# Reordering the seven-product block multiply in the FFN down projection: product and fold order, a fourth PSUM bank, and earlier weight splits

A Trainium2 kernel in raw Bass, reviewed for correctness before it was run.

## The reference

~~~python
import jax, jax.numpy as jnp
from jax import lax
import numpy as np
D_MODEL = 2048
BATCH = 1
SEQ = 256
DEPTH = 1
CHUNK = 64
EPS = 1e-6
RET_HEADS = 8
RET_QK_DIM = D_MODEL // 16
RET_V_DIM = D_MODEL // 8
RET_QK_WIDTH = RET_HEADS * RET_QK_DIM
RET_V_WIDTH = RET_HEADS * RET_V_DIM
ROPE_BASE = 10000.0
ATT_HEAD_DIM = 64
ATT_Q_HEADS = D_MODEL // ATT_HEAD_DIM
ATT_KV_HEADS = ATT_Q_HEADS // 8
ATT_Q_WIDTH = ATT_Q_HEADS * ATT_HEAD_DIM
ATT_KV_WIDTH = ATT_KV_HEADS * ATT_HEAD_DIM
ATT_WINDOW = 128
WIN_CHUNKS = ATT_WINDOW // CHUNK
SPLITS = (RET_QK_WIDTH, RET_QK_WIDTH, RET_V_WIDTH, RET_V_WIDTH, ATT_Q_WIDTH, ATT_KV_WIDTH, ATT_KV_WIDTH)
IN_WIDTH = sum(SPLITS)
N_BRANCHES = 2
D_FF = 4 * D_MODEL
kernel_name = "hybrid_retention_swa_sink_gated_block"
def rms_norm(x, g):
    xf = x.astype(jnp.float32)
    y = xf * lax.rsqrt(jnp.mean(xf * xf, axis=-1, keepdims=True) + EPS)
    return (y * g.astype(jnp.float32)).astype(x.dtype)
def rotary(t, pos):
    half = t.shape[-1] // 2
    inv = ROPE_BASE ** (-jnp.arange(half, dtype=jnp.float32) / half)
    ang = pos[:, None] * inv[None, :]
    cos = jnp.cos(ang)[None, :, None, :]
    sin = jnp.sin(ang)[None, :, None, :]
    tf = t.astype(jnp.float32)
    t1, t2 = tf[..., :half], tf[..., half:]
    return jnp.concatenate([t1 * cos - t2 * sin, t1 * sin + t2 * cos], axis=-1)
def retention_chunkwise(q, k, v):
    b, s, h, dk = q.shape
    dv = v.shape[-1]
    nc = s // CHUNK
    log_gamma = jnp.log1p(-jnp.exp2(-5.0 - jnp.arange(h, dtype=jnp.float32)))
    qc = q.astype(jnp.float32).reshape(b, nc, CHUNK, h, dk)
    kc = (k.astype(jnp.float32) * dk ** -0.5).reshape(b, nc, CHUNK, h, dk)
    vc = v.astype(jnp.float32).reshape(b, nc, CHUNK, h, dv)
    pos = jnp.arange(CHUNK, dtype=jnp.float32)
    intra_decay = jnp.exp(log_gamma[:, None, None] * jnp.abs(pos[:, None] - pos[None, :]))
    scores = jnp.einsum('bnihd,bnjhd->bnhij', qc, kc) * intra_decay
    intra = jnp.einsum('bnhij,bnjhe->bnihe', scores, vc)
    k_decay = jnp.exp(log_gamma[:, None] * (CHUNK - 1 - pos)[None, :])
    kv = jnp.einsum('bnjhd,hj,bnjhe->nbhde', kc, k_decay, vc)
    chunk_decay = jnp.exp(log_gamma * CHUNK)[:, None, None]
    def step(state, kv_n):
        return state * chunk_decay + kv_n, state
    init = jnp.zeros((b, h, dk, dv), jnp.float32)
    _, states = lax.scan(step, init, kv)
    q_decay = jnp.exp(log_gamma[:, None] * (pos + 1.0)[None, :])
    inter = jnp.einsum('bnihd,hi,nbhde->bnihe', qc, q_decay, states)
    return (intra + inter).reshape(b, s, h, dv)
def sliding_window_gqa_sinks(q, k, v, sinks):
    b, s, hq, dh = q.shape
    hkv = k.shape[2]
    g = hq // hkv
    nc = s // CHUNK
    prev = WIN_CHUNKS - 1
    qc = q.reshape(b, nc, CHUNK, hkv, g, dh)
    def windows(t):
        tp = jnp.pad(t.reshape(b, nc, CHUNK, hkv, dh), ((0, 0), (prev, 0), (0, 0), (0, 0), (0, 0)))
        return jnp.concatenate([tp[:, i:i + nc] for i in range(WIN_CHUNKS)], axis=2)
    kw, vw = windows(k), windows(v)
    logits = jnp.einsum('bnqhgd,bnkhd->bhgnqk', qc, kw).astype(jnp.float32) * (dh ** -0.5)
    key_chunk = jnp.arange(nc)[:, None] - prev + jnp.arange(WIN_CHUNKS * CHUNK)[None, :] // CHUNK
    valid = (key_chunk >= 0)[:, None, :]
    logits = jnp.where(valid, logits, -jnp.inf)
    sink = sinks.astype(jnp.float32).reshape(hkv, g)[None, :, :, None, None, None]
    m = jnp.maximum(jnp.max(logits, axis=-1, keepdims=True), sink)
    p = jnp.exp(logits - m)
    p = p / (jnp.sum(p, axis=-1, keepdims=True) + jnp.exp(sink - m))
    out = jnp.einsum('bhgnqk,bnkhd->bnqhgd', p.astype(v.dtype), vw)
    return out.reshape(b, s, hq * dh)
def setup_inputs(seed: int = 0) -> dict:
    key = jax.random.key(seed)
    ks = jax.random.split(key, 14)
    f32 = jnp.float32
    def w(k, shape, fan_in):
        return jax.random.normal(k, shape, f32) * (fan_in ** -0.5)
    def gain(k, shape):
        return 1.0 + 0.02 * jax.random.normal(k, shape, f32)
    return {
        "x": jax.random.normal(ks[0], (BATCH, SEQ, D_MODEL), f32),
        "norm_mix_g": gain(ks[1], (DEPTH, D_MODEL)),
        "w_in": w(ks[2], (DEPTH, D_MODEL, IN_WIDTH), D_MODEL),
        "ret_norm_g": gain(ks[3], (DEPTH, RET_V_WIDTH)),
        "attn_sinks": 0.5 * jax.random.normal(ks[4], (DEPTH, ATT_Q_HEADS), f32),
        "w_ret_branch": w(ks[5], (DEPTH, RET_V_WIDTH, D_MODEL), RET_V_WIDTH),
        "w_attn_branch": w(ks[6], (DEPTH, ATT_Q_WIDTH, D_MODEL), ATT_Q_WIDTH),
        "w_gate": w(ks[7], (DEPTH, D_MODEL, N_BRANCHES * D_MODEL), D_MODEL),
        "w_out": w(ks[8], (DEPTH, D_MODEL, D_MODEL), D_MODEL),
        "norm_ffn_g": gain(ks[9], (DEPTH, D_MODEL)),
        "w_up": w(ks[10], (DEPTH, D_MODEL, D_FF), D_MODEL),
        "w_down": w(ks[11], (DEPTH, D_FF, D_MODEL), D_FF),
        "norm_final_g": gain(ks[12], (D_MODEL,)),
    }
def reference(x, norm_mix_g, w_in, ret_norm_g, attn_sinks, w_ret_branch, w_attn_branch,
              w_gate, w_out, norm_ffn_g, w_up, w_down, norm_final_g):
    b, s, _ = x.shape
    pos = jnp.arange(s, dtype=jnp.float32)
    offsets = np.cumsum(SPLITS)[:-1].tolist()
    for l in range(DEPTH):
        h = rms_norm(x, norm_mix_g[l])
        proj = jnp.einsum('bsd,de->bse', h, w_in[l])
        rq, rk, rv, rg, aq, ak, av = jnp.split(proj, offsets, axis=-1)
        rq = rotary(rq.reshape(b, s, RET_HEADS, RET_QK_DIM), pos)
        rk = rotary(rk.reshape(b, s, RET_HEADS, RET_QK_DIM), pos)
        ret = retention_chunkwise(rq, rk, rv.reshape(b, s, RET_HEADS, RET_V_DIM))
        ret = ret * lax.rsqrt(jnp.mean(ret * ret, axis=-1, keepdims=True) + EPS)
        ret = ret.reshape(b, s, RET_V_WIDTH) * ret_norm_g[l].astype(jnp.float32)
        ret = (jax.nn.silu(rg.astype(jnp.float32)) * ret).astype(x.dtype)
        y_ret = jnp.einsum('bse,ed->bsd', ret, w_ret_branch[l])
        att = sliding_window_gqa_sinks(aq.reshape(b, s, ATT_Q_HEADS, ATT_HEAD_DIM),
                                       ak.reshape(b, s, ATT_KV_HEADS, ATT_HEAD_DIM),
                                       av.reshape(b, s, ATT_KV_HEADS, ATT_HEAD_DIM),
                                       attn_sinks[l])
        y_att = jnp.einsum('bse,ed->bsd', att, w_attn_branch[l])
        gates = jax.nn.sigmoid(jnp.einsum('bsd,de->bse', h, w_gate[l]).astype(jnp.float32))
        g_ret, g_att = jnp.split(gates, N_BRANCHES, axis=-1)
        merged = (g_ret * y_ret.astype(jnp.float32) + g_att * y_att.astype(jnp.float32)).astype(x.dtype)
        x = x + jnp.einsum('bsd,de->bse', merged, w_out[l])
        h2 = rms_norm(x, norm_ffn_g[l])
        u = jnp.square(jax.nn.relu(jnp.einsum('bsd,df->bsf', h2, w_up[l])))
        x = x + jnp.einsum('bsf,fd->bsd', u, w_down[l])
    return rms_norm(x, norm_final_g)
_drawn_inputs = setup_inputs
def setup_inputs(seed=0):
    import zlib
    import numpy as np
    out = dict(_drawn_inputs(seed))
    spreads = {}
    factors = {'norm_mix_g': 3.837,
     'ret_norm_g': 22.49,
     'attn_sinks': 195.07,
     'norm_ffn_g': 11.478,
     'norm_final_g': 24.535}
    for name, (base, spread) in spreads.items():
        noise = np.random.default_rng([zlib.crc32(name.encode()), seed]).standard_normal(out[name].shape)
        drawn = base * np.exp(spread * noise) if base else spread * noise
        out[name] = __import__('jax').numpy.asarray(drawn.astype(out[name].dtype))
    for name, factor in factors.items():
        out[name] = (out[name] * factor).astype(out[name].dtype)
    return out
~~~

## The kernel before

This version passed the check below.

Parts that the change does not touch are left out, as marked.

~~~python
import concourse.bass as bass
from concourse import mybir
from contextlib import ExitStack
import numpy as np
P = 128
D = 2048
S = 256
TILES = S // P
COLS = 512
KCH = D // P
UNITS = 8
UCH = KCH // UNITS
SQ = 32
LOADS = 4
GROUPS = D // COLS
GCH = COLS // P
EPS = 1e-6
CHUNK = 64
NCHUNK = S // CHUNK
PAIRS = NCHUNK // 2
RET_HEADS = 8
RET_QK = D // 16
RET_V = D // 8
ATT_D = 64
KV_HEADS = 4
RET_COLS = S + (S - P)
ATT_SCALE = ATT_D ** -0.5
OFF_RQK = 0
OFF_RV = 2 * RET_HEADS * RET_QK
OFF_RG = OFF_RV + D
OFF_AQ = OFF_RG + D
OFF_AKV = OFF_AQ + D
SMALL = P + 2 * TILES * (RET_QK // 2) + 4 * KCH
KEYS = [(0, CHUNK, 0), (0, 2 * CHUNK, 0), (CHUNK, 2 * CHUNK, 1), (2 * CHUNK, 2 * CHUNK, 2)]
class Block:
    def __init__(self, first, step=0, j=0, shift=0, ends=UNITS - 1):
# ... lines 37 to 43 left out
        self.second = first == 1 and not later(j)
    def unit(self, u):
        return self.number * UNITS + (self.shift + u + 1)
    def done(self):
        return self.unit(self.ends)
    def raw_at(self, u):
# ... lines 50 to 58 left out
    def part(self, u):
        return self.number * UNITS + (self.shift + u - 1)
    def low(self, u):
        return self.part(u)
def later(n):
# ... lines 64 to 74 left out
        self.before, self.base, self.here = self.total, j * per + (self.total - first * per), 0
    def leave_loop(self, turns, per):
        assert self.here == per, (self.here, per)
        self.total = self.before + turns * per
        self.base, self.here = self.total, 0
LAST = 68
FFN = 37
B6 = 37
SUMS, MIXED, PRODUCTS = 3, 4, 3
BOUNDARY_FOLDS, LATE_FOLDS = 5, 7
BOUNDARY = (2, 3, 3)
LATE = {0:(0,1,3)}
EVERY = True
AGAIN = any(c == GROUPS - 2 for _, _, c in LATE.values())
GROUPS_OF_QUARTER = EVERY + len(LATE)
FOLDS_OF_QUARTER = BOUNDARY_FOLDS * EVERY + LATE_FOLDS * len(LATE)
MIXES_OF_QUARTER = 1 + AGAIN
TURNS_OF_QUARTER = GROUPS + AGAIN
class Group:
    def __init__(self, entries, at, n, folds_before, mixed, pair, standing):
        self.entries, self.at, self.n, self.folds_before, self.mixed = entries, at, n, folds_before, mixed
        (self.j, self.k, c), self.standing = pair, standing
        self.c = c
        self.upper, self.lower = slice(c * GCH, c * GCH + UCH), slice(c * GCH + UCH, c * GCH + GCH)
    def sums(self, m):
        return self.n * (SUMS + 1) + m
    def halves(self, m):
        return self.n * SUMS + m
    def products(self, m):
        return self.n * PRODUCTS + m
    def folds(self, m):
        return self.folds_before + m
class Quarter:
    def __init__(self, q, first, last):
# ... lines 109 to 112 left out
        for i in range(GROUPS):
            hosted = i in LATE and not first
            E = Block(B6 + i, 8, q, before)
# ... lines 116 to 138 left out
        self.boundary = Group(self.J, at, q * GROUPS_OF_QUARTER, q * FOLDS_OF_QUARTER,
                              q * MIXES_OF_QUARTER + 1, BOUNDARY, True) if standing else None
    def of_down(self, left_out, standing):
        return [UNITS - n - (UCH if standing and c in BOUNDARY[:2] else 0) for c, n in enumerate(left_out)]
    def end(self, left_out, standing):
        units = self.of_down(left_out, standing)
        return -left_out[0] - left_out[1] + units[2] + (4 if standing else 0) - UNITS, units[3] - 1
    def turn(self, q, i):
        return q * TURNS_OF_QUARTER + i
ACT_COLS, DVE_COLS = 768, 640
WARM_UP = 10
OWN_STAGE1, OWN_STAGE2, OWN_STAGE3, OWN_STAGE4 = 12, 1, 1, 1
def build(nc, x, x_t, w_in, w_ret, w_att, w_gate, w_out, w_up, w_down, g_fin,
          small_c, decay_c, out):
    f32, f32r = mybir.dt.float32, mybir.dt.float32r
    ALU, ACT, AX = mybir.AluOpType, mybir.ActivationFunctionType, mybir.AxisListType
    ds = bass.ds
    ctx = ExitStack()
    with ctx:
# ... lines 158 to 164 left out
        def sem(name):
            return ctx.enter_context(nc.semaphore(name))
        K = 1024
# ... lines 168 to 236 left out
        acc = [ctx.enter_context(nc.psum_tensor(f"acc{i}", [P, TILES, COLS], f32)) for i in range(2)]
        banks = ctx.enter_context(nc.psum_tensor("banks", [P, PAIRS, 2, 4, P], f32))
        tps, pts = banks[:, 0].rearrange("p e b n -> p (e b n)").rearrange("p (m n) -> p m n", n=S), banks[:, 1]
        flat = "p a b -> p (a b)"
        rs_ps = [pts[:, 1].rearrange(flat), pts[:, 0].rearrange(flat)]
        score = [banks[:, pair] for pair in range(PAIRS)]
        attended = banks[:].rearrange("p a e b n -> p (a e) (b n)").rearrange("p c (h x q) -> p h x c q", h=2, q=CHUNK)
        out_ps = tps.rearrange("p (i t) e -> p i t e", t=TILES)
        chain, second, third = rs_ps[1], rs_ps[0], banks[:, 0, 0].rearrange(flat)
        raw_full = [sem(f"raw_full{s}") for s in range(LOADS)]
        hi_ready, lo_ready, unit_done = sem("hi_ready"), sem("lo_ready"), sem("unit_done")
        evacuated = [sem("evacuated0"), sem("evacuated1")]
        xt_full = [sem(f"xt_full{u}") for u in range(UNITS)]
        first_full, second_full = sem("first_full"), sem("second_full")
        even_full = [sem(f"even_full{s}") for s in range(1, LOADS)]
        second_hi, second_lo = sem("second_hi"), sem("second_lo")
        xt_gained, xt_hi = sem("xt_gained"), sem("xt_hi")
        half_hi, half_lo = sem("half_hi"), sem("half_lo")
        warm = sem("warm")
# ... lines 256 to 286 left out
        T_K, T_Q = 0, 1
# ... lines 288 to 297 left out
        QUADS = P // SQ
        parking = nc.dram_tensor("parking", (GROUPS, P, TILES * COLS), f32, kind="Internal").ap()
# ... lines 300 to 319 left out
        def unpaired(bank):
            return bank.rearrange("p (n b) -> p b n", b=2)
        def unpaired_tiles(banks):
            return banks.rearrange("p t (n b) -> p t b n", b=2)
        def by_half(cols):
# ... lines 325 to 329 left out
        def _(sp):
            def load(B, src, s):
# ... lines 332 to 335 left out
                elif not B.very_first:
                    sp.wait_ge(lo_ready, B.number * UNITS + (B.shift + 2 * s - UNITS))
                at = B.slot(2 * s)
                sp.dma_start(raw[:, GCH * at:GCH * (at + 1), :],
# ... lines 340 to 355 left out
            for at in (slice(0, gmix_at.start), slice(gmix_at.stop, SMALL)):
                sp.dma_start(small[:, at], small_c[:, at]).then_inc(const_full, 16)
            sp.wait_ge(unit_done, 1)
            load_block(Block(1), w_in, OFF_AQ)
            load_block(Block(2), w_in, OFF_RQK)
# ... lines 361 to 416 left out
            def stage6(q, first, last=False):
                Q = Quarter(q, first, last)
# ... lines 419 to 449 left out
        def _(pe):
# ... lines 451 to 539 left out
            def stage1(j, first):
                A, R = Block(B1, 2, j), Block(B1 + 1, 2, j)
# ... lines 542 to 572 left out
            def stage3(j, first):
                V, G = Block(B3, 2, j), Block(B3 + 1, 2, j)
# ... lines 575 to 627 left out
            def stage6(q, first, last=False):
                Q = Quarter(q, first, last)
# ... lines 630 to 667 left out
                else:
                    gemm(Q.K, tb_hi, tb_lo, 0, Q.units[3])
            def product(bank, left, right, start=False, stop=False, alone=True):
                (a_hi, a_lo), (w_hi, w_lo) = left, right
                for kk in range(UCH):
# ... lines 673 to 677 left out
            def seven_products(G, J=None, K=None):
                E, u = G.entries, G.at
                upper, lower = G.upper, G.lower
                mixed_hi, mixed_lo = mixed_halves(G.c)
                def units(k, t):
                    return tb_hi[:, k, tokens[t]], tb_lo[:, k, tokens[t]]
                def weights(u):
                    return whi[:, E.ring_at(u), :], wlo[:, E.ring_at(u), :]
                S1, S3, S2, S4 = [(mixed_hi[:, m], mixed_lo[:, m]) for m in range(MIXED)]
                T1, T2, T3 = [(sum_hi[:, m], sum_lo[:, m]) for m in range(SUMS)]
                pe.wait_ge(lo_ready, E.low(u))
                product(chain, units(upper, 0), weights(u), start=True, stop=True).then_inc(unit_done, 1)
                pe.wait_ge(lo_ready, E.low(u + 1))
                if G.standing:
                    product(acc[J.parity][:, 0, :], units(lower, 0), weights(u + 1), stop=True, alone=False).then_inc(unit_done, 1)
                else:
                    product(second, units(lower, 0), weights(u + 1), start=True, stop=True).then_inc(unit_done, 1)
                pe.wait_ge(mixed_lo_ready, G.mixed)
                pe.wait_ge(sum_lo_ready, G.halves(2))
                pe.wait_ge(folded, G.folds(1))
                product(chain, S2, T2, stop=True).then_inc(product_done, 1)
                if G.standing:
                    pe.wait_ge(evacuated[K.parity], K.turn)
                right = acc[K.parity][:, 0, :] if G.standing else third
                product(right, S1, T1, start=True, stop=True).then_inc(product_done, 1)
                pe.wait_ge(sum_lo_ready, G.halves(3))
                pe.wait_ge(folded, G.folds(2))
                product(chain, S3, T3, stop=True).then_inc(product_done, 1)
                pe.wait_ge(lo_ready, E.low(u + 2))
                pe.wait_ge(folded, G.folds(3))
                product(right, S4, weights(u + 2), stop=not G.standing).then_inc(unit_done, 1)
                pe.wait_ge(lo_ready, E.low(u + 3))
                if G.standing:
                    product(acc[J.parity][:, 1, :], units(lower, 1), weights(u + 3), stop=True, alone=False).then_inc(unit_done, 1)
                else:
                    pe.wait_ge(folded, G.folds(4))
                    product(chain, units(lower, 1), weights(u + 3), stop=True).then_inc(unit_done, 1)
            def rest_of_unit(B, u, w, tiles):
                for kk in range(UCH):
                    k = u * UCH + kk
                    for t in tiles:
                        for n, (a, b) in enumerate(((tb_hi, w[0]), (tb_hi, w[1]), (tb_lo, w[0]))):
                            done = nc.tensor.matmul(paired(acc[B.parity][:, t, :]), a[:, k, tokens[t]], halves_in_turn(b[:, kk, :]),
                                                    start=(t == 1 and k == 0 and n == 0), stop=(k == (B.ends + 1) * UCH - 1 and n == 2),
                                                    skip_group_check=True)
                return done
            def rest(B):
                for u in range(B.ends + 1):
                    pe.wait_ge(lo_ready, B.low(u))
                    at = B.ring_at(u)
                    rest_of_unit(B, u, (whi[:, at, :], wlo[:, at, :]), range(TILES)).then_inc(unit_done, 1)
            def rest_by_tile(B):
                for t in range(TILES):
                    for u in range(B.ends + 1):
                        if t == 0:
                            pe.wait_ge(lo_ready, B.low(u))
                        done = rest_of_unit(B, u, [last_slot(part, u + 2) for part in range(2)], (t,))
                    done.then_inc(tile_done, 1)
            stage6(0, True)
            with pe.Fori(1, 3) as q:
# ... lines 738 to 740 left out
        def _(act):
            def split(B, u0, u1):
                for u in range(u0, u1):
# ... lines 744 to 747 left out
                    if not B.very_first or u >= 4:
                        act.wait_ge(unit_done, B.unit(u - 4))
                    nc.scalar.activation(whi[:, B.ring_at(u), :], raw[:, B.raw_at(u), :],
                                         ACT.Copy).then_inc(hi_ready, 1)
            def scaled(B, dst, func, scale):
                act.wait_ge(unit_done, B.done())
                for t in range(TILES):
                    last = nc.scalar.activation(by_half(dst[:, t, :]), unpaired(acc[B.parity][:, t, :]), func, scale=scale[:, t:t + 1])
# ... lines 756 to 776 left out
            def probs_out(g, pair):
                n = g * PAIRS + pair
                act.wait_ge(pt_full, n + 1)
                nc.scalar.activation(probT[:, pair], banks[:, pair], ACT.Copy).then_inc(pt_ready, 1)
            def attended_hi(g):
                act.wait_ge(av_full, g * PAIRS + PAIRS)
# ... lines 783 to 792 left out
            B = Block(0)
# ... lines 794 to 830 left out
            def stage1(j, first):
                A, R = Block(B1, 2, j), Block(B1 + 1, 2, j)
                if first:
# ... lines 834 to 839 left out
                    act.wait_ge(rstd_ready, 1)
                    act.wait_ge(unit_done, Block(0).unit(UNITS - 1))
                    kd = buf[1][:].rearrange("p t (g e d) -> p t g e d", e=2, d=ATT_D)
                    vd = vwin[:].rearrange("p w g (e d) -> p w g e d", e=2)
# ... lines 844 to 881 left out
            with act.Fori(1, 4) as j:
                G, A = Block(B2, 2, j), Block(B2 + 1, 2, j)
# ... lines 884 to 902 left out
            def stage3(j, first):
                V, G = Block(B3, 2, j), Block(B3 + 1, 2, j)
# ... lines 905 to 926 left out
            def stage4(j, first):
                G, R = Block(B4, 2, j), Block(B4 + 1, 2, j)
# ... lines 929 to 944 left out
            with act.Fori(1, 4) as j:
                stage4(j, False)
            def residual_squares(B, j, done, unread=buf[3]):
                act.wait_ge(evacuated[B.parity], B.turn + 1)
                for t in range(TILES):
                    last = nc.scalar.activation(unread[:, t, :], mix[:, t, j * COLS:(j + 1) * COLS], ACT.Square,
                                                accum_out=ssq2[:, t, j:j + 1])
                last.then_inc(done, 1)
            for j in range(GROUPS + 1):
                B = Block(B5 + j)
# ... lines 955 to 966 left out
            def stage6(q, first, last=False):
                Q = Quarter(q, first, last)
# ... lines 969 to 971 left out
                for i in range(1 if first else 0, GROUPS):
# ... lines 973 to 977 left out
                    if i:
# ... lines 979 to 982 left out
                        if Q.late[i - 1]:
                            act.wait_ge(sum_lo_ready, Q.late[i - 1].halves(3))
                        squared_relu(Q.up[i - 1][1])
                    if AGAIN and not first and i == 1:
# ... lines 987 to 1003 left out
                if Q.late[3]:
                    act.wait_ge(sum_lo_ready, Q.late[3].halves(3))
                squared_relu(Q.up[3][1])
                if wide:
                    split(Q.down[0], 4, 5)
                    park(q * 4 + 4, 3)
                    split(Q.down[0], 5, 6)
                    split(Q.down[1], 0, 1)
                else:
                    split(Q.down[1], 0, 1)
                    park(q * 4 + 4, 3)
                    split(Q.down[1], 1, 2)
                fetch_next(Q, q, 4, first)
                if wide:
                    split(Q.down[1], 1, 4)
                    hi_from_exchanged(Q.turn(q, 4), 3)
                    split(Q.down[1], 4, 5)
                    mixed_hi_of(GROUPS - 1, q * MIXES_OF_QUARTER)
                    split(Q.down[1], 5, 6)
                    if last:
                        for j in range(2):
                            split(Q.down_end[j], 6, 8)
                else:
                    split(Q.down[1], 2, 4)
                    split(Q.J, 0, 1)
                    hi_from_exchanged(Q.turn(q, 4), 3)
                    split(Q.J, 1, 2)
                    mixed_hi_of(GROUPS - 1, q * MIXES_OF_QUARTER)
                if last:
                    residual_squares(Q.down_end[0], 0, down_sq, buf[1])
                done = 0 if wide else 2
                if Q.boundary:
                    split_for_seven(Q.boundary, Q.J, done, Q.down_end[1] if last else None)
                else:
                    split(Q.J, done, Q.units[2])
                if last:
                    split_last(Q.K, 0, UNITS - 2)
                    residual_squares(Q.J, 2, down_sq, buf[1])
                else:
                    split(Q.K, 0, Q.units[3])
# ... lines 1044 to 1067 left out
            def split_for_seven(G, B, begin, squares_of=None, parks=None):
                u = G.at
                split(B, begin, u - 1)
                if parks:
                    park(*parks)
                if squares_of:
                    residual_squares(squares_of, 1, down_sq, buf[1])
                sums_hi(G, 0, 1)
                sums_hi(G, 1, 2)
                split(B, u - 1, u)
                sums_hi(G, 2, 3)
                split(B, u, u + 3)
                act.wait_ge(sum_set, G.sums(SUMS + 1))
                split(B, u + 3, u + 4)
            def sums_hi(G, m, n):
                act.wait_ge(sum_set, G.sums(n))
                nc.scalar.activation(sum_hi[:, m], weight_sums(G)[m], ACT.Copy).then_inc(sum_hi_ready, 1)
            def split_last(B, u0, u1):
                for u in range(u0, u1):
                    if u % 2 == 0:
                        act.wait_ge(raw_full[B.slot(u)], B.filled(u))
                    if u < 2:
                        act.wait_ge(unit_done, B.unit(u - 4))
                    nc.scalar.activation(last_slot(0, u + 2), raw[:, B.raw_at(u), :], ACT.Copy).then_inc(hi_ready, 1)
            def squared_relu(B):
                scaled(B, buf[0], ACT.Relu, rstd2).then_inc(evacuated[B.parity], 1)
                act.wait_ge(evacuated[B.parity], B.turn + 1)
                nc.scalar.activation(buf[0][:], buf[0][:], ACT.Square).then_inc(u_ready, 1)
            stage6(0, True)
# ... lines 1097 to 1111 left out
        def _(dve):
            V_ = nc.vector
            mine = Steps(own)
            def split(B, u0, u1):
                for u in range(u0, u1):
                    dve.wait_ge(hi_ready, B.part(u))
                    at = B.ring_at(u)
                    V_.tensor_tensor(wlo[:, at, :], raw[:, B.raw_at(u), :],
                                     whi[:, at, :].bitcast(f32), ALU.subtract).then_inc(lo_ready, 1)
            pieces = [(i, o) for i in range(0, P, SQ) for o in range(0, P, SQ)]
            def turn(src, dst, n0, n1, done=None):
                for i, o in pieces[n0:n1]:
                    last = V_.transpose(dst(i, o), src[i:i + SQ, :, :, o:o + SQ])
                if done:
                    last.then_inc(done, 1)
            def by_chunk(src):
                return src.rearrange("p t (m f) -> p m t f", f=P)
# ... lines 1129 to 1131 left out
            def to_queries(i, o):
                at = i % CHUNK
                return qT[o:o + SQ].rearrange("p (t c) m n -> p m t c n", t=TILES)[:, :, :, i // CHUNK, at:at + SQ]
            def split_and_turn(B, u0, u1, before, src, ready, n):
                dve.wait_ge(ready, n)
                dve.wait_ge(t_free, before)
                for u in range(u0, u1):
                    at = [16 * (u - u0 + i) // (u1 - u0) for i in range(2)]
                    turn(by_chunk(src), to_tokens(turned), at[0], at[1], t_full if u == u1 - 1 else None)
                    split(B, u, u + 1)
            def turn_among(B, before, src, ready, n, order=((3, 0, 7), (4, 7, 10), (5, 10, 14))):
                dve.wait_ge(ready, n)
                dve.wait_ge(t_free, before)
                for u, n0, n1 in order:
# ... lines 1146 to 1148 left out
            def gain(turn, dst, gains, g):
                dve.wait_ge(t_full, turn + 1)
                gsl = gains[:, ds(g * GCH, GCH)].unsqueeze(2).to_broadcast([P, GCH, S])
                V_.tensor_tensor(dst[:].rearrange("p t (k n) -> p (t k) n", n=S), turned, gsl, ALU.mult).then_inc(t_free, 1)
            def lo_by_halves(n, src, hi, lo, g, done):
                for h in range(2):
                    at = ds(g * GCH + h * UCH, UCH)
                    dve.wait_ge(t_hi, n * 2 + (h - 1))
                    V_.tensor_tensor(lo[:, at, :], src[:, h * UCH:(h + 1) * UCH, :], hi[:, at, :].bitcast(f32),
                                     ALU.subtract).then_inc((first_half, done)[h], 1)
            def lo_from_gained(n, src, hi, lo, g, done):
                lo_by_halves(n, src[:].rearrange("p t (k n) -> p (t k) n", n=S), hi, lo, g, done)
            def lo_from_turned(n, hi, lo, g):
# ... lines 1162 to 1164 left out
            B = Block(0)
# ... lines 1166 to 1177 left out
            dve.wait_ge(second_hi, 2)
            V_.tensor_tensor(wlo[:, 1, :], raw[:, 1, :], whi[:, 1, :].bitcast(f32), ALU.subtract).then_inc(second_lo, 1)
            lo_of_x(1, 1)
            for k in range(UCH, 2 * UCH):
                dve.wait_ge(half_hi, k - UCH + 1)
                V_.tensor_tensor(wlo[:, k, :], raw[:, k, :], whi[:, k, :].bitcast(f32), ALU.subtract).then_inc(half_lo, 1)
            for u in range(2, UNITS):
                lo_of_x(u, u)
                if u < 4:
                    k = u * UCH
                    dve.wait_ge(half_hi, u + 1)
                    V_.tensor_tensor(wlo[:, k, :], raw[:, k, :], whi[:, k, :].bitcast(f32), ALU.subtract).then_inc(half_lo, 1)
                    dve.wait_ge(hi_ready, B.part(u))
                    V_.tensor_tensor(wlo[:, k + 1, :], raw[:, k + 1, :], whi[:, k + 1, :].bitcast(f32), ALU.subtract).then_inc(lo_ready, 1)
                else:
                    split(B, u, u + 1)
# ... lines 1194 to 1202 left out
            def maxima(g, pair):
# ... lines 1204 to 1212 left out
                mine.wait(dve)
                V_.tensor_tensor(of_pair[2], of_pair[1], sinks, ALU.subtract).then_inc(negm_ready, 1)
            def normalise(g, pair):
                n = g * PAIRS + pair
# ... lines 1217 to 1268 left out
            def stage1(j, first):
                A, R = Block(B1, 2, j), Block(B1 + 1, 2, j)
# ... lines 1271 to 1317 left out
            def gated_attention(j):
                B = Block(B2 + 1, 2, j)
# ... lines 1320 to 1345 left out
            def tail3(j, B):
                split(B, 0, 2)
                dve.wait_ge(rssq_ready, j + 1)
                V_.tensor_scalar(msq[:], ssqr[:].rearrange("p i t -> p (i t)"), 1.0 / RET_V, EPS, ALU.mult, ALU.add).then_inc(rms_ready, 1)
                split(B, 2, 3)
                dve.wait_ge(rpow_ready, j + 1)
# ... lines 1352 to 1361 left out
                V_.scalar_tensor_tensor(buf[3][:].rearrange(flat), buf[2][:].rearrange(flat), 1.0,
                                        buf[3][:].rearrange(flat), ALU.add, ALU.mult).then_inc(gated_ready, 1)
                split(B, 4, 5)
                dve.wait_ge(gated_ready, j + 1)
# ... lines 1366 to 1374 left out
            def decayed(j):
# ... lines 1376 to 1379 left out
                for i in range(2):
                    dve.wait_ge(ptr_hi_ready, j * 2 + (i + 1))
                    V_.tensor_tensor(ptr_lo[:, i, :], ptr[:, i, :], ptr_hi[:, i, :].bitcast(f32), ALU.subtract).then_inc(ptr_ready, 1)
            def values_lo(j, B):
                dve.wait_ge(v_hi_ready, j + 1)
# ... lines 1385 to 1388 left out
            def stage3(j, first):
                V, G = Block(B3, 2, j), Block(B3 + 1, 2, j)
# ... lines 1391 to 1409 left out
            def merge(j):
                B = Block(B4 + 1, 2, j)
                dve.wait_ge(unit_done, B.done())
                mine.wait(dve)
                dve.wait_ge(t_full, j + T_STAGE4)
                V_.tensor_tensor(by_half_tiles(buf[3][:]), by_half_tiles(buf[2][:]), unpaired_tiles(acc[0][:]),
                                 ALU.mult).then_inc(evacuated[0], 1)
                dve.wait_ge(evacuated[0], B.turn + 1)
                V_.tensor_tensor(buf[3][:], buf[3][:], mix[:, :, ds(j * COLS, COLS)], ALU.add).then_inc(m_ready, 1)
            def stage4(j, first):
                G, R = Block(B4, 2, j), Block(B4 + 1, 2, j)
# ... lines 1421 to 1437 left out
            def add_residual(B, j):
                dve.wait_ge(unit_done, B.done())
                sl = mix[:, :, j * COLS:(j + 1) * COLS]
                V_.tensor_tensor(by_half_tiles(sl), by_half_tiles(sl), unpaired_tiles(acc[B.parity][:]),
                                 ALU.add).then_inc(evacuated[B.parity], 1)
            def inverse_rms(done):
                mine.step(V_.tensor_reduce(sum2[:], ssq2[:], AX.X, ALU.add))
                mine.wait(dve)
                V_.tensor_scalar(msq[:, 0:2], sum2[:], 1.0 / D, EPS, ALU.mult, ALU.add).then_inc(done, 1)
            for j in range(GROUPS + 1):
                B = Block(B5 + j)
# ... lines 1449 to 1469 left out
            def stage6(q, first, last=False):
                Q = Quarter(q, first, last)
                for i in range(1 if first else 0, GROUPS):
# ... lines 1473 to 1483 left out
                        split(E, 2, 4)
                        turn_in_quads(q * 4 + i)
                        if i == 1 and AGAIN and not first:
                            mixed_lo_of(GROUPS - 2, (q - 1) * MIXES_OF_QUARTER + 1)
                    if G:
                        if i:
                            dve.wait_ge(quads_turned, q * 4 + i)
                        sums_for_seven(G, (q - 1) * MIXES_OF_QUARTER + (2 if AGAIN and i else 1))
                        fold_in_passing(G, tail)
                        split(tail, 7, 8)
                    else:
                        split(E, 4, 8)
                split(Q.down[0], 0, 2)
                lo_from_exchanged(q * 4 + 15, 2)
                split(Q.down[0], 2, 4)
                turn_in_quads(q * 4 + 4)
                wide = Q.units[0] > 4
                if wide:
                    split(Q.down[0], 4, 6)
                split(Q.down[1], 0, 3)
                if not last:
                    add_residual(Q.down_end[0], 0)
                split(Q.down[1], 3, 4)
                if not wide:
                    split(Q.J, 0, 1)
                mixed_tokens(Q.turn(q, 4), q * MIXES_OF_QUARTER)
                lo_from_exchanged(q * 4 + 16, 3)
                if wide:
                    split(Q.down[1], 4, 5)
                else:
                    split(Q.J, 1, 2)
                mixed_lo_of(GROUPS - 1, q * MIXES_OF_QUARTER)
                if wide:
                    split(Q.down[1], 5, 6)
                if last:
                    split(Q.down_end[0], 6, 8)
                    split(Q.down_end[1], 6, 7)
                    add_residual(Q.down_end[0], 0)
                    split(Q.down_end[1], 7, 8)
                G = Q.boundary
                done = 0 if wide else 2
                ready = min(3, G.at - 2) if G else 3
                split(Q.J, done, ready)
                add_residual(Q.down_end[1], 1)
                if G:
                    split(Q.J, ready, G.at - 2)
                    sums_for_seven(G, G.mixed)
                    fold_to_bank(G, Q.K, split_last if last else split)
                else:
                    split(Q.J, ready, Q.units[2])
                    split(Q.K, 0, 3)
                    add_residual(Q.J, 2)
# ... lines 1536 to 1544 left out
            def mixed_lo_of(c, before):
                hi, lo = mixed_halves(c)
                dve.wait_ge(mixed_hi_ready, before + 1)
                V_.tensor_tensor(lo[:], mixed, hi[:].bitcast(f32), ALU.subtract).then_inc(mixed_lo_ready, 1)
            def lo_from_exchanged(n, g):
                for h in range(2):
# ... lines 1551 to 1553 left out
                    V_.tensor_tensor(lo, by_block[:, h * GCH:(h + 1) * GCH], hi.bitcast(f32),
                                     ALU.subtract).then_inc((first_half, t_free)[h], 1)
            def sums_for_seven(G, mixes):
                E, u = G.entries, G.at
                left_up, left_low, right_low, right_up = corners(G)
                T1, T2, T3 = weight_sums(G)
                dve.wait_ge(raw_full[E.slot(u)], E.filled(u))
                dve.wait_ge(corner_full, G.n * 16 + 16)
                V_.tensor_tensor(T1, left_up, right_up, ALU.add).then_inc(sum_set, 1)
                dve.wait_ge(raw_full[E.slot(u + 2)], E.filled(u + 2))
                dve.wait_ge(sum_set, G.sums(1))
                V_.tensor_tensor(T2, T1, right_low, ALU.add).then_inc(sum_set, 1)
                split(E, u - 2, u - 1)
                dve.wait_ge(mixed_lo_ready, mixes)
                V_.tensor_tensor(T3, right_up, right_low, ALU.add).then_inc(sum_set, 1)
                sums_lo(G, 0)
                dve.wait_ge(sum_set, G.sums(3))
                V_.tensor_tensor(right_up, T2, left_low, ALU.add).then_inc(sum_set, 1)
                split(E, u - 1, u)
                sums_lo(G, 1)
                split(E, u, u + 2)
                sums_lo(G, 2)
            def fold_to_bank(G, K, part):
                E, u = G.entries, G.at
                split(E, u + 2, u + 3)
                dve.wait_ge(unit_done, E.unit(u))
                fold(0, G.j, chain, ALU.add)
                split(E, u + 3, u + 4)
                dve.wait_ge(product_done, G.products(1))
                fold(0, G.k, chain, ALU.subtract)
                dve.wait_ge(product_done, G.products(2))
                fold(1, G.k, acc[K.parity][:, 0, :], ALU.add)
                part(K, 0, 1)
                dve.wait_ge(product_done, G.products(3))
                dve.wait_ge(folded, G.folds(3))
                fold(1, G.k, chain, ALU.subtract)
                fold(1, G.j, chain, ALU.add)
                part(K, 1, 2)
                dve.wait_ge(folded, G.folds(5))
                add_residual(E, G.j)
                part(K, 2, K.ends + 1)
            def fold_in_passing(G, B):
                E, u = G.entries, G.at
                split(E, u + 2, u + 3)
                dve.wait_ge(unit_done, E.unit(u))
                fold(0, G.j, chain, ALU.add)
                split(E, u + 3, u + 4)
                dve.wait_ge(product_done, G.products(1))
                fold(0, G.k, chain, ALU.subtract)
                dve.wait_ge(product_done, G.products(2))
                fold(1, G.k, third, ALU.add)
                dve.wait_ge(product_done, G.products(3))
                dve.wait_ge(folded, G.folds(3))
                fold(1, G.k, chain, ALU.subtract)
                split(B, 6, 7)
                fold(0, G.j, second, ALU.add)
                dve.wait_ge(unit_done, E.unit(u + 2))
                fold(0, G.k, third, ALU.add)
                dve.wait_ge(unit_done, E.unit(u + 3))
                fold(1, G.j, chain, ALU.add)
            def mixed_tokens(turn, before):
                dve.wait_ge(exchanged, turn * QUADS * 16)
                (a11, a21), (a12, a22) = [[by_tile[:, half, t] for t in range(TILES)] for half in (slice(0, UCH), slice(UCH, GCH))]
                m = [mixed[:, c].rearrange("p k (i n) -> p k i n", n=SQ) for c in range(MIXED)]
                V_.tensor_tensor(m[0], a21, a22, ALU.subtract).then_inc(mixed_set, 1)
                V_.tensor_tensor(m[1], a11, a21, ALU.subtract).then_inc(mixed_set, 1)
                dve.wait_ge(mixed_set, before * MIXED + 1)
                V_.tensor_tensor(m[2], m[0], a11, ALU.subtract).then_inc(mixed_set, 1)
                dve.wait_ge(mixed_set, before * MIXED + 3)
                V_.tensor_tensor(m[3], m[2], a12, ALU.add).then_inc(mixed_set, 1)
            def sums_lo(G, m):
                dve.wait_ge(sum_hi_ready, G.halves(m + 1))
                V_.tensor_tensor(sum_lo[:, m], weight_sums(G)[m], sum_hi[:, m].bitcast(f32), ALU.subtract).then_inc(sum_lo_ready, 1)
            def fold(t, j, bank, how):
                sl = by_half(mix[:, t, j * COLS:(j + 1) * COLS])
                V_.tensor_tensor(sl, sl, unpaired(bank), how).then_inc(folded, 1)
            def split_last(B, u0, u1):
                for u in range(u0, u1):
                    dve.wait_ge(hi_ready, B.part(u))
                    V_.tensor_tensor(last_slot(1, u + 2), raw[:, B.raw_at(u), :],
                                     last_slot(0, u + 2).bitcast(f32), ALU.subtract).then_inc(lo_ready, 1)
            stage6(0, True)
            with dve.Fori(1, 3) as q:
# ... lines 1637 to 1639 left out
            for B in (Block(LAST - 3), Block(LAST - 2), Block(LAST - 1)):
                dve.wait_ge(evacuated[B.parity], B.turn + 1)
            early = (GROUPS - 1) * COLS
            V_.tensor_tensor(final[:, :, 0:early], mix[:, :, 0:early],
                             gfin[:, 0:early].unsqueeze(1).to_broadcast([P, TILES, early]), ALU.mult).then_inc(final_g, 1)
            dve.wait_ge(down_sq, 3)
            for t in range(TILES):
                sl = mix[:, t, early:D]
                dve.wait_ge(tile_done, t + 1)
                V_.tensor_tensor(by_half(sl), by_half(sl), unpaired(acc[0][:, t, :]), ALU.add).then_inc(added, 1)
                dve.wait_ge(added, t + 1)
                V_.tensor_tensor(final[:, t, early:D], sl, gfin[:, early:D], ALU.mult).then_inc(final_g, 1)
                dve.wait_ge(last_sq, t + 1)
                mine.step(V_.tensor_reduce(sum2[:, t:t + 1], ssq2[:, t, :], AX.X, ALU.add))
                mine.wait(dve)
                V_.tensor_scalar(msq[:, t:t + 1], sum2[:, t:t + 1], 1.0 / D, EPS, ALU.mult, ALU.add).then_inc(ms3_ready, 1)
                dve.wait_ge(rstd3_ready, t + 1)
                dve.wait_ge(final_g, t + 2)
# ... lines 1658 to 1695 left out
def kernel(x, norm_mix_g, w_in, ret_norm_g, attn_sinks, w_ret_branch, w_attn_branch, w_gate, w_out,
# ... lines 1697 to 1714 left out
    for name, a in given.items():
        arrays["in_" + name] = np.ascontiguousarray(a)
        args[name] = nc.dram_tensor("in_" + name, a.shape, mybir.dt.float32, kind="ExternalInput").ap()
    out = nc.dram_tensor("out_0", (S, D), mybir.dt.float32, kind="ExternalOutput").ap()
# ... lines 1719 to 1722 left out
~~~

## The change

The change reorders the seven products so that TensorE waits less on VectorE. S1·T1 now runs as soon as the first weight sum is split, the S4 product precedes S3·T3, and the last product of a late group gets its own bank, `fourth`, so it need not wait for the chain bank to be folded. VectorE folds follow the new order, with one extra fold per late group. The weight-sum residues and unit splits move ahead of the fourth sum, and ScalarE and VectorE split the first units of `Q.J` earlier.

~~~diff
--- before.py
+++ after.py
@@ -80,9 +80,9 @@
 LAST = 68
 FFN = 37
 B6 = 37
 SUMS, MIXED, PRODUCTS = 3, 4, 3
-BOUNDARY_FOLDS, LATE_FOLDS = 5, 7
+BOUNDARY_FOLDS, LATE_FOLDS = 5, 8
 BOUNDARY = (2, 3, 3)
 LATE = {0:(0,1,3)}
 EVERY = True
 AGAIN = any(c == GROUPS - 2 for _, _, c in LATE.values())
@@ -242,8 +242,9 @@
         score = [banks[:, pair] for pair in range(PAIRS)]
         attended = banks[:].rearrange("p a e b n -> p (a e) (b n)").rearrange("p c (h x q) -> p h x c q", h=2, q=CHUNK)
         out_ps = tps.rearrange("p (i t) e -> p i t e", t=TILES)
         chain, second, third = rs_ps[1], rs_ps[0], banks[:, 0, 0].rearrange(flat)
+        fourth = banks[:, 0, 1].rearrange(flat)
         raw_full = [sem(f"raw_full{s}") for s in range(LOADS)]
         hi_ready, lo_ready, unit_done = sem("hi_ready"), sem("lo_ready"), sem("unit_done")
         evacuated = [sem("evacuated0"), sem("evacuated1")]
         xt_full = [sem(f"xt_full{u}") for u in range(UNITS)]
@@ -692,27 +693,27 @@
                     product(acc[J.parity][:, 0, :], units(lower, 0), weights(u + 1), stop=True, alone=False).then_inc(unit_done, 1)
                 else:
                     product(second, units(lower, 0), weights(u + 1), start=True, stop=True).then_inc(unit_done, 1)
                 pe.wait_ge(mixed_lo_ready, G.mixed)
-                pe.wait_ge(sum_lo_ready, G.halves(2))
-                pe.wait_ge(folded, G.folds(1))
-                product(chain, S2, T2, stop=True).then_inc(product_done, 1)
+                pe.wait_ge(sum_lo_ready, G.halves(1))
                 if G.standing:
                     pe.wait_ge(evacuated[K.parity], K.turn)
                 right = acc[K.parity][:, 0, :] if G.standing else third
                 product(right, S1, T1, start=True, stop=True).then_inc(product_done, 1)
+                pe.wait_ge(sum_lo_ready, G.halves(2))
+                pe.wait_ge(folded, G.folds(1))
+                product(chain, S2, T2, stop=True).then_inc(product_done, 1)
+                pe.wait_ge(lo_ready, E.low(u + 2))
+                pe.wait_ge(folded, G.folds(2))
+                product(right, S4, weights(u + 2), stop=not G.standing).then_inc(unit_done, 1)
                 pe.wait_ge(sum_lo_ready, G.halves(3))
-                pe.wait_ge(folded, G.folds(2))
+                pe.wait_ge(folded, G.folds(3))
                 product(chain, S3, T3, stop=True).then_inc(product_done, 1)
-                pe.wait_ge(lo_ready, E.low(u + 2))
-                pe.wait_ge(folded, G.folds(3))
-                product(right, S4, weights(u + 2), stop=not G.standing).then_inc(unit_done, 1)
                 pe.wait_ge(lo_ready, E.low(u + 3))
                 if G.standing:
                     product(acc[J.parity][:, 1, :], units(lower, 1), weights(u + 3), stop=True, alone=False).then_inc(unit_done, 1)
                 else:
-                    pe.wait_ge(folded, G.folds(4))
-                    product(chain, units(lower, 1), weights(u + 3), stop=True).then_inc(unit_done, 1)
+                    product(fourth, units(lower, 1), weights(u + 3), start=True, stop=True).then_inc(unit_done, 1)
             def rest_of_unit(B, u, w, tiles):
                 for kk in range(UCH):
                     k = u * UCH + kk
                     for t in tiles:
@@ -1011,9 +1012,9 @@
                     split(Q.down[1], 0, 1)
                 else:
                     split(Q.down[1], 0, 1)
                     park(q * 4 + 4, 3)
-                    split(Q.down[1], 1, 2)
+                    split(Q.down[1], 1, 3)
                 fetch_next(Q, q, 4, first)
                 if wide:
                     split(Q.down[1], 1, 4)
                     hi_from_exchanged(Q.turn(q, 4), 3)
@@ -1023,16 +1024,17 @@
                     if last:
                         for j in range(2):
                             split(Q.down_end[j], 6, 8)
                 else:
-                    split(Q.down[1], 2, 4)
-                    split(Q.J, 0, 1)
+                    split(Q.down[1], 3, 4)
+                    split(Q.J, 0, 2)
                     hi_from_exchanged(Q.turn(q, 4), 3)
-                    split(Q.J, 1, 2)
                     mixed_hi_of(GROUPS - 1, q * MIXES_OF_QUARTER)
+                done = 0 if wide else 2
                 if last:
+                    split(Q.J, 0, 2)
                     residual_squares(Q.down_end[0], 0, down_sq, buf[1])
-                done = 0 if wide else 2
+                    done = 2
                 if Q.boundary:
                     split_for_seven(Q.boundary, Q.J, done, Q.down_end[1] if last else None)
                 else:
                     split(Q.J, done, Q.units[2])
@@ -1073,11 +1075,11 @@
                 if squares_of:
                     residual_squares(squares_of, 1, down_sq, buf[1])
                 sums_hi(G, 0, 1)
                 sums_hi(G, 1, 2)
-                split(B, u - 1, u)
+                split(B, u - 1, u + 1)
                 sums_hi(G, 2, 3)
-                split(B, u, u + 3)
+                split(B, u + 1, u + 3)
                 act.wait_ge(sum_set, G.sums(SUMS + 1))
                 split(B, u + 3, u + 4)
             def sums_hi(G, m, n):
                 act.wait_ge(sum_set, G.sums(n))
@@ -1489,9 +1491,8 @@
                         if i:
                             dve.wait_ge(quads_turned, q * 4 + i)
                         sums_for_seven(G, (q - 1) * MIXES_OF_QUARTER + (2 if AGAIN and i else 1))
                         fold_in_passing(G, tail)
-                        split(tail, 7, 8)
                     else:
                         split(E, 4, 8)
                 split(Q.down[0], 0, 2)
                 lo_from_exchanged(q * 4 + 15, 2)
@@ -1504,27 +1505,29 @@
                 if not last:
                     add_residual(Q.down_end[0], 0)
                 split(Q.down[1], 3, 4)
                 if not wide:
-                    split(Q.J, 0, 1)
+                    split(Q.J, 0, 2)
                 mixed_tokens(Q.turn(q, 4), q * MIXES_OF_QUARTER)
                 lo_from_exchanged(q * 4 + 16, 3)
+                done = 0 if wide else 2
+                ready = min(3, Q.boundary.at - 2) if Q.boundary else 3
                 if wide:
                     split(Q.down[1], 4, 5)
                 else:
-                    split(Q.J, 1, 2)
+                    split(Q.J, done, ready)
                 mixed_lo_of(GROUPS - 1, q * MIXES_OF_QUARTER)
                 if wide:
                     split(Q.down[1], 5, 6)
                 if last:
                     split(Q.down_end[0], 6, 8)
-                    split(Q.down_end[1], 6, 7)
+                    split(Q.down_end[1], 6, 8)
+                    split(Q.J, 0, 1)
                     add_residual(Q.down_end[0], 0)
-                    split(Q.down_end[1], 7, 8)
+                    split(Q.J, 1, ready)
+                elif wide:
+                    split(Q.J, done, ready)
                 G = Q.boundary
-                done = 0 if wide else 2
-                ready = min(3, G.at - 2) if G else 3
-                split(Q.J, done, ready)
                 add_residual(Q.down_end[1], 1)
                 if G:
                     split(Q.J, ready, G.at - 2)
                     sums_for_seven(G, G.mixed)
@@ -1565,53 +1568,57 @@
                 V_.tensor_tensor(T2, T1, right_low, ALU.add).then_inc(sum_set, 1)
                 split(E, u - 2, u - 1)
                 dve.wait_ge(mixed_lo_ready, mixes)
                 V_.tensor_tensor(T3, right_up, right_low, ALU.add).then_inc(sum_set, 1)
+                split(E, u - 1, u)
                 sums_lo(G, 0)
+                split(E, u, u + 2)
+                sums_lo(G, 1)
+                sums_lo(G, 2)
                 dve.wait_ge(sum_set, G.sums(3))
                 V_.tensor_tensor(right_up, T2, left_low, ALU.add).then_inc(sum_set, 1)
-                split(E, u - 1, u)
-                sums_lo(G, 1)
-                split(E, u, u + 2)
-                sums_lo(G, 2)
+            def first_folds(G):
+                E, u = G.entries, G.at
+                dve.wait_ge(unit_done, E.unit(u))
+                fold(0, G.j, chain, ALU.add)
+                split(E, u + 2, u + 3)
             def fold_to_bank(G, K, part):
                 E, u = G.entries, G.at
-                split(E, u + 2, u + 3)
-                dve.wait_ge(unit_done, E.unit(u))
-                fold(0, G.j, chain, ALU.add)
+                first_folds(G)
+                dve.wait_ge(product_done, G.products(1))
+                fold(1, G.k, acc[K.parity][:, 0, :], ALU.add)
                 split(E, u + 3, u + 4)
-                dve.wait_ge(product_done, G.products(1))
+                dve.wait_ge(product_done, G.products(2))
                 fold(0, G.k, chain, ALU.subtract)
-                dve.wait_ge(product_done, G.products(2))
-                fold(1, G.k, acc[K.parity][:, 0, :], ALU.add)
                 part(K, 0, 1)
                 dve.wait_ge(product_done, G.products(3))
-                dve.wait_ge(folded, G.folds(3))
+                dve.wait_ge(folded, G.folds(2))
                 fold(1, G.k, chain, ALU.subtract)
                 fold(1, G.j, chain, ALU.add)
                 part(K, 1, 2)
                 dve.wait_ge(folded, G.folds(5))
                 add_residual(E, G.j)
                 part(K, 2, K.ends + 1)
             def fold_in_passing(G, B):
                 E, u = G.entries, G.at
-                split(E, u + 2, u + 3)
-                dve.wait_ge(unit_done, E.unit(u))
-                fold(0, G.j, chain, ALU.add)
+                first_folds(G)
+                dve.wait_ge(product_done, G.products(1))
+                fold(1, G.k, third, ALU.add)
                 split(E, u + 3, u + 4)
-                dve.wait_ge(product_done, G.products(1))
+                dve.wait_ge(product_done, G.products(2))
                 fold(0, G.k, chain, ALU.subtract)
-                dve.wait_ge(product_done, G.products(2))
-                fold(1, G.k, third, ALU.add)
-                dve.wait_ge(product_done, G.products(3))
                 dve.wait_ge(folded, G.folds(3))
-                fold(1, G.k, chain, ALU.subtract)
+                fold(0, G.j, second, ALU.add)
                 split(B, 6, 7)
-                fold(0, G.j, second, ALU.add)
                 dve.wait_ge(unit_done, E.unit(u + 2))
                 fold(0, G.k, third, ALU.add)
+                dve.wait_ge(product_done, G.products(3))
+                fold(1, G.k, chain, ALU.subtract)
+                fold(1, G.j, chain, ALU.add)
+                split(B, 7, 8)
                 dve.wait_ge(unit_done, E.unit(u + 3))
-                fold(1, G.j, chain, ALU.add)
+                dve.wait_ge(folded, G.folds(7))
+                fold(1, G.j, fourth, ALU.add)
             def mixed_tokens(turn, before):
                 dve.wait_ge(exchanged, turn * QUADS * 16)
                 (a11, a21), (a12, a22) = [[by_tile[:, half, t] for t in range(TILES)] for half in (slice(0, UCH), slice(UCH, GCH))]
                 m = [mixed[:, c].rearrange("p k (i n) -> p k i n", n=SQ) for c in range(MIXED)]
~~~

## The check

The check is the build for the chip, then a run in the instruction-level simulator with its race detector on. The run must end, and the outputs must be finite and agree with the reference within bounds. The ways it can end:

A. it passes
B. a data race: two accesses to the same memory (SBUF, PSUM or DRAM) that nothing orders, a PSUM bank conflict among them
C. a semaphore race: a wait that different increments can meet, or an increment or clear that is not ordered with a wait and can change what the wait sees
D. deadlock or hang: instructions wait on each other for ever, whether the build finds the cycle, the simulator stops, or the run times out
E. NaN or inf turns up in an output or on the way
F. wrong values: finite, but they differ from the reference by more than the check allows
G. a read of memory that was never written or still holds another tile's data, or an access out of bounds
H. the build refuses the kernel: no space, an operand or instruction that the hardware rules do not allow, or a check of the builder such as low-precision accumulation
I. the chip stops the program with an error

## The review, before the run

**Fold counts.** A late group now folds (0,j) chain, (1,k) third, (0,k) chain, (0,j) second, (0,k) third, (1,k) chain, (1,j) chain, (1,j) fourth. That is eight, matching `LATE_FOLDS = 8`. The boundary still has five. The algebra is unchanged, since (1,j) still receives the chain plus the last product.

**PSUM against PE.**
- S2·T2 waits `folds(1)`, the fold that reads chain.
- S4 waits `folds(2)`, the fold that reads `third` or `acc[K]`.
- S3·T3 waits `folds(3)`, the second read of chain.
- `fourth` is `banks[:, 0, 1]`, apart from chain, second and third. It is written with `start=True` and read after `E.unit(u + 3)`. No shown stage 6 code uses that bank otherwise.

**product_done and unit_done.** Products are now S1T1, S2T2, S3T3, and the folds wait 1, 2, 3 in that sense. `unit_done` still rises in order u, u+1, u+2, u+3.

**Read-modify-write of `mix`.** Folds 4, 5 and 6 of a late group sit behind `folds(3)`, and fold 8 behind `folds(7)`. At the boundary, fold 4 sits behind `folds(2)` and `add_residual` behind `folds(5)`. These are ordered.

**Split order and deadlock.** Here `Q.units[0]` appears to be 6, so `wide` holds. In the last quarter both engines take down_end[0] 6–7, down_end[1] 6–7, then J0, J1, so the hi and lo counts agree. `add_residual(down_end[0])` needs no later split. `evacuated[K.parity]` is met before `sums_for_seven`. ScalarE's hi of u+1 needs only T3 and PE unit u-3. No cycle appears.

**Sum storage.** ScalarE waits `G.sums(SUMS + 1)` before unit u+3, so its later writes over T2 follow the fourth sum.

**Least trusted: `sums_for_seven` and raw reuse.** The fourth sum is `V_.tensor_tensor(right_up, T2, left_low, ALU.add)`. The waits on `raw_full[E.slot(u)]` and the order of the four corners indicate that `left_low` is the raw weight of unit u+1, in the slot of units u and u+1.

SP refills a raw slot after `sp.wait_ge(lo_ready, B.number * UNITS + (B.shift + 2 * s - UNITS))`. Take base as the number of down[0]:
- down[0] and down[1] each have six units, so J has shift -4. Its group starts at u = 6 and J has ten units.
- K then has shift -2. Its load s = 2 lands eight units after J's unit 6, which is the same slot.
- The wait is (base+3)·8 - 2 + 4 - 8 = base·8 + 18.
- `J.low(7)` is (base+2)·8 - 4 + 6 = base·8 + 18.

So the refill is released by the lo split of unit u+1.

Before the change, the fourth sum stood ahead of `split(E, u, u + 2)`. Any `lo_ready` that released the refill therefore also proved the read of `left_low` finished. Now the order is `split(E, u, u + 2)`, `sums_lo(G, 1)`, `sums_lo(G, 2)`, then the fourth sum. The semaphore that frees the slot fires three instructions before its last read. SP waits on `lo_ready`, not `sum_set`, in the code shown, and the change adds no wait to SP.

The window is real. Two 1024-column fp32 `tensor_tensor` operations take a little over 1 µs each by the Trainium skill's VectorE page, while a DMA has a fixed cost of about 2 µs. The load can land before or during the read. Late groups have the same exposure through units 2 and 3 of the next up block.

`right_low` and `right_up` are safe: their slot is freed by lo of u+3, which follows the fourth sum. `left_up` is safe because T1 reads it first.

The detector should report the unordered DMA write against the VectorE read. A hidden SP wait on `sum_set` would close it, and the old order needed none.

Chances: A 14%, B 74%, C 2%, D 4%, E 1%, F 3%, G 1%, H 1%, I 0%.

Forecast: B

## The result

The version failed with a data race.

~~~text
RaceCondition: Single-core race (core 0)
WRITE(raw_56) without proper synchronization with prior op READ(raw_56) which is DVE instruction #966, but this WRITE is only synchronized with DVE instructions through #963. The current op is SDMA packets on HWDGE queue of SP (qSPDynamicHW) engines 0,1,2,3,4,5,6,7,8,9,10,11,12,13,14,15 (#197 on engine 0).
Prior Instruction I-9768 : DVE TensorTensor wait:S[sum_set]>=3 out=[dt.float32@raw_56_set+5120:[[8192, 128], [1, 1024]]] in=[dt.float32@sum_two_106_set:[[1024, 128], [1, 1024]], dt.float32@raw_56_set+3072:[[8192, 128], [1, 1024]]] op=AluOpType.add  update:S[sum_set]++1
Current Instruction I-618 :  SP DMACopy wait:S[lo_ready]>=346 out=[dt.float32@raw_56_set+2048:[[8192, 128], [512, 4], [1, 512]]] in=[dt.float32@in_w_down_set+2098688:[[2048, 128], [262144, 4], [1, 512]]] queue=qSPDynamicHW mode=Copy oob_is_err=True cce_op=AluOpType.bypass single_packet=False ant_dge_precooked=True  update:S[raw_full1]+=16
~~~

## The repair

A later version passed the same check. Against the failing version:

~~~diff
--- before.py
+++ after.py
@@ -1564,24 +1564,23 @@
                 dve.wait_ge(corner_full, G.n * 16 + 16)
                 V_.tensor_tensor(T1, left_up, right_up, ALU.add).then_inc(sum_set, 1)
                 dve.wait_ge(raw_full[E.slot(u + 2)], E.filled(u + 2))
                 dve.wait_ge(sum_set, G.sums(1))
                 V_.tensor_tensor(T2, T1, right_low, ALU.add).then_inc(sum_set, 1)
                 split(E, u - 2, u - 1)
                 dve.wait_ge(mixed_lo_ready, mixes)
                 V_.tensor_tensor(T3, right_up, right_low, ALU.add).then_inc(sum_set, 1)
                 split(E, u - 1, u)
-                sums_lo(G, 0)
-                split(E, u, u + 2)
-                sums_lo(G, 1)
-                sums_lo(G, 2)
                 dve.wait_ge(sum_set, G.sums(3))
                 V_.tensor_tensor(right_up, T2, left_low, ALU.add).then_inc(sum_set, 1)
+                split(E, u, u + 2)
+                for m in range(SUMS):
+                    sums_lo(G, m)
             def first_folds(G):
                 E, u = G.entries, G.at
                 dve.wait_ge(unit_done, E.unit(u))
                 fold(0, G.j, chain, ALU.add)
                 split(E, u + 2, u + 3)
             def fold_to_bank(G, K, part):
                 E, u = G.entries, G.at
                 first_folds(G)
                 dve.wait_ge(product_done, G.products(1))
~~~

## Why

**The lines.** The change moved `V_.tensor_tensor(right_up, T2, left_low, ALU.add)` to the end of `sums_for_seven`, behind `split(E, u, u + 2)`, `sums_lo(G, 1)` and `sums_lo(G, 2)`. That add is the last reader of `left_low`. The slot holding `left_low` is released by the `lo_ready` increment of the split of unit u+1, which now comes before the add.

**The tool's numbers.**
- The read waits `S[sum_set]>=3`. `G.sums(3)` is n·4 + 3, so n = 0, which is the boundary group of quarter 0.
- It reads 1024 elements at `raw_56_set+3072` and writes at `+5120`. In raw units of 1024 elements these are positions 3 and 5.
- The DMA writes 2048 elements at `+2048`, positions 2 and 3, and increments `raw_full1`. It therefore covers `left_low`.
- Its source offset is 2098688 = 1024·2048 + 1536, that is row 1024, column group 3. Two 128-row chunks make a unit, so this is units 4 and 5 of K, the load with s = 2.
- Its wait is number·8 + shift + 2·2 − 8 = 346, so number·8 + shift = 350. That is block 44 with shift −2.
- J is then block 43 with shift −4 and `G.at` 6. `J.low(7)` is 344 − 4 + 7 − 1 = 346, the lo split of unit u+1.
- Counting back from the read, DVE #966, through `sums_lo(G, 2)` and `sums_lo(G, 1)` gives #963 for that split. This is exactly where the tool says the write's synchronization ends.

**The order of events.** VectorE splits unit u+1, and `lo_ready` reaches 346. SP may then issue K's load over positions 2 and 3. VectorE still has two `sums_lo` and the fourth sum to run. Nothing orders that sum before the load. In the old order the fourth sum preceded `split(E, u, u + 2)`, so the value 346 also meant that `left_low` had been read.

**The repair.** It puts the wait on `G.sums(3)` and the fourth sum back ahead of `split(E, u, u + 2)`. VectorE takes its instructions in order, so the increment that lets SP refill the slot again follows the last read. This cures the ordering. It does not hide the report, and SP's wait needs no change. Because `sums_for_seven` serves late groups too, the fourth sum again precedes that split there. No run shown reports one in a late group.

The repair also places all three `sums_lo` after the two splits. Their place relative to the fourth sum has no bearing on the reported pair. Moving only the wait and the fourth sum up should be enough (not run).

The new product order, the `fourth` bank, `LATE_FOLDS`, `first_folds`, both fold functions, the earlier splits of `Q.J` and the ScalarE reordering are untouched by the repair. The later version passed with them, so they are not the cause.

**Not settled.** The lines that build `Block`, `corners` and `weight_sums` are left out, so raw positions and shifts are inferred. The offsets, wait values and DVE instruction numbers worked through above fit them. The report names one race and compares no outputs, so it does not show whether the values would have come out wrong in this run.

## On a chip

Harm is possible: the load could replace part of `left_low` before or while VectorE reads it, and quarter 0's fourth sum would then mix in K's weights and give wrong outputs with no error. This rests on the code's order and on the Trainium skill's architecture overview, which calls unsynchronised concurrent access to the same memory a real hazard. Whether the load lands early enough depends on timing that nothing shown measures.

## The review in hindsight

The review was right in letter and cause. The deciding step was to work out what SP's refill wait proves: it computed "base·8 + 18" for K's load and the same value for `J.low(7)`, then saw that the fourth sum had moved behind that split. With base 41 this is 346, the number in the tool's message. Its phrase "fires three instructions before its last read" matches #963 against #966. Its reading of `left_low` as unit u+1 is borne out by the offset 3072.

One side remark lacks support. "its later writes over T2 follow the fourth sum" speaks of ScalarE writes over T2, but no write in the lines shown can be identified as one; the message only names T2's tensor as `sum_two_106`. Nothing in the forecast depended on it.

The late-group exposure it mentions is a fair reading of shared code, but the report names only the boundary group of quarter 0 and does not test it.

## What to carry to other kernels

When an instruction moves within one engine's queue, list every buffer it reads and find the semaphore value that lets another queue refill that buffer. If the increment belonged to an instruction that used to come after the read, the move can break a guarantee that no explicit wait states. Evaluate the refill's wait with real numbers, find the instruction that produces that value, and check that every reader of the slot, on any engine, is still ordered before it.
